# A change to a kernel

A Trainium2 kernel in Tile. Each change is traced through the code before it is run; then its result is given, and at the end why.

## The inputs

From the reference program:

~~~python
D_MODEL = 1024
BATCH = 1
SEQ = 1024
DEPTH = 2
N_EVEN = (DEPTH + 1) // 2
N_ODD = DEPTH // 2
Q_BLOCK = 128
RMS_EPS = 1e-6
NEG_INF = -1e30
FOX_HEADS = 8
FOX_HEAD_DIM = 64
FOX_WIDTH = FOX_HEADS * FOX_HEAD_DIM
FORGET_BIAS_MEAN = 3.0
MLA_HEADS = 8
MLA_NOPE_DIM = 64
MLA_ROPE_DIM = 32
MLA_V_DIM = 64
MLA_Q_RANK = 384
MLA_KV_RANK = 256
ROPE_THETA = 10000.0
EVEN_IN_WIDTH = 3 * FOX_WIDTH + FOX_HEADS + MLA_Q_RANK + MLA_KV_RANK + MLA_ROPE_DIM
EVEN_MIX_WIDTH = FOX_WIDTH + MLA_HEADS * MLA_V_DIM
DIFF_HEADS = 8
DIFF_HEAD_DIM = 64
DIFF_V_DIM = 2 * DIFF_HEAD_DIM
ODD_IN_WIDTH = 4 * DIFF_HEADS * DIFF_HEAD_DIM + DIFF_HEADS * DIFF_V_DIM
ODD_MIX_WIDTH = DIFF_HEADS * DIFF_V_DIM
D_FF = 2816
CONV_WIDTH = 3
kernel_name = 'hybrid_fox_mla_diffattn_convffn_trunk'
_drawn_inputs = setup_inputs
def setup_inputs(seed: int = 0) -> dict:
    key = jax.random.key(seed)
    ks = jax.random.split(key, 23)
    f32 = jnp.float32
    def nrm(k, shape, scale):
        return jax.random.normal(k, shape, f32) * scale
    def gain(k, shape):
        return 1.0 + nrm(k, shape, 0.1)
    return {
        'x': nrm(ks[0], (BATCH, SEQ, D_MODEL), 1.0),
        'norm_mix_pre': gain(ks[1], (DEPTH, D_MODEL)),
        'norm_mix_post': gain(ks[2], (DEPTH, D_MODEL)),
        'norm_ffn_pre': gain(ks[3], (DEPTH, D_MODEL)),
        'norm_ffn_post': gain(ks[4], (DEPTH, D_MODEL)),
        'even_w_in': nrm(ks[5], (N_EVEN, D_MODEL, EVEN_IN_WIDTH), D_MODEL ** -0.5),
        'even_b_forget': FORGET_BIAS_MEAN + nrm(ks[6], (N_EVEN, FOX_HEADS), 0.5),
        'even_q_norm': gain(ks[7], (N_EVEN, MLA_Q_RANK)),
        'even_w_uq': nrm(ks[8], (N_EVEN, MLA_Q_RANK, MLA_HEADS * (MLA_NOPE_DIM + MLA_ROPE_DIM)), MLA_Q_RANK ** -0.5),
        'even_kv_norm': gain(ks[9], (N_EVEN, MLA_KV_RANK)),
        'even_w_ukv': nrm(ks[10], (N_EVEN, MLA_KV_RANK, MLA_HEADS * (MLA_NOPE_DIM + MLA_V_DIM)), MLA_KV_RANK ** -0.5),
        'even_w_out': nrm(ks[11], (N_EVEN, EVEN_MIX_WIDTH, D_MODEL), EVEN_MIX_WIDTH ** -0.5),
        'odd_w_in': nrm(ks[12], (N_ODD, D_MODEL, ODD_IN_WIDTH), D_MODEL ** -0.5),
        'odd_lambda_q1': nrm(ks[13], (N_ODD, DIFF_HEAD_DIM), 0.1),
        'odd_lambda_k1': nrm(ks[14], (N_ODD, DIFF_HEAD_DIM), 0.1),
        'odd_lambda_q2': nrm(ks[15], (N_ODD, DIFF_HEAD_DIM), 0.1),
        'odd_lambda_k2': nrm(ks[16], (N_ODD, DIFF_HEAD_DIM), 0.1),
        'odd_subln': gain(ks[17], (N_ODD, DIFF_V_DIM)),
        'odd_w_out': nrm(ks[18], (N_ODD, ODD_MIX_WIDTH, D_MODEL), ODD_MIX_WIDTH ** -0.5),
        'ffn_w_up': nrm(ks[19], (DEPTH, D_MODEL, 2 * D_FF), D_MODEL ** -0.5),
        'ffn_conv_w': nrm(ks[20], (DEPTH, CONV_WIDTH, D_FF), CONV_WIDTH ** -0.5),
        'ffn_conv_b': nrm(ks[21], (DEPTH, D_FF), 0.02),
        'ffn_w_down': nrm(ks[22], (DEPTH, D_FF, D_MODEL), D_FF ** -0.5),
    }
def setup_inputs(seed=0):
    import zlib
    import numpy as np
    out = dict(_drawn_inputs(seed))
    spreads = {}
    factors = {'odd_lambda_k1': 2.951, 'ffn_conv_b': 3.415, 'odd_lambda_k2': 3.269}
    for name, (base, spread) in spreads.items():
        noise = np.random.default_rng([zlib.crc32(name.encode()), seed]).standard_normal(out[name].shape)
        drawn = base * np.exp(spread * noise) if base else spread * noise
        out[name] = jnp.asarray(drawn.astype(out[name].dtype))
    for name, factor in factors.items():
        out[name] = (out[name] * factor).astype(out[name].dtype)
    return out
~~~

## The kernel

This version passes the check below. Parts that the changes do not touch are left out, as marked.

~~~python
import math
from contextlib import ExitStack
from itertools import chain
import concourse.bass as bass
import concourse.tile as tile
from concourse import mybir
from concourse.masks import make_identity
from concourse._compat import with_exitstack
F32 = mybir.dt.float32
F32R = mybir.dt.float32r
I32 = mybir.dt.int32
BF16 = mybir.dt.bfloat16
AF = mybir.ActivationFunctionType
ALU = mybir.AluOpType
PSUM = bass.MemoryType.PSUM
DRAM = bass.MemoryType.DRAM
P = 128
S = 1024
D = 1024
KT = 8
FF = 2816
NF = 22
NP = 11
TAIL = 5
FOX_DENSE = (21, 21, 16, 16, 21, 21, 5, 13)
DIFF_DENSE = (29, 31, 28, 32, 30, 30, 28, 25)
GRAIN = 1
LAG = 8
NA = 2
PP = 1
WU = 16
VB = ("mm", "mm", "S", "S") * 2
LV = 1
AH = (1, 1)
VT = "Q"
SB = 4
P2T = "mm"
MLA_DENSE = (8, 8, 6, 6, 6, 7, 18, 18)
HALF = 512
EPS = 1e-6
BIG = 3.0e38
LAMBDA_INIT = 0.8 - 0.6 * math.exp(-0.3)
MLA_SCALE = 96.0 ** -0.5
C_CW = 0
C_CB = 132
C_SUB = 176
C_QN = 177
C_KVN = 180
C_BF = 182
NCOL = 183
def R(ap):
    return ap.bitcast(F32R)
@with_exitstack
def trunk(ctx: ExitStack, tc: tile.TileContext, a: dict):
    nc = tc.nc
    sb = ctx.enter_context(tc.tile_pool(name="sb", bufs=1))
    ps = ctx.enter_context(tc.tile_pool(name="ps", bufs=1, space=PSUM))
    dr = ctx.enter_context(tc.tile_pool(name="dr", bufs=1, space=DRAM))
    BUFS = dict(X=14, Q=18, T=6, raw=2, WL=8)
    SHAPE = dict(X=[P, 4, HALF], Q=[P, HALF], T=[P, 1024], raw=[P, 1024], WL=[P, HALF])
    cnt = [0]
    def nm(s):
        cnt[0] += 1
        return f"{s}{cnt[0]}"
    def buf(tag, name):
        return sb.tile(SHAPE[tag], F32, tag=tag, name=nm(name), bufs=BUFS[tag])
    PB = dict(S=2, mm=2, tr=3, pv=1)
    def bank(tag, n=HALF):
        return ps.tile([P, n], F32, tag=tag, name=nm("ps" + tag), bufs=PB[tag])
    def small(n, tag, bufs=SB):
        return sb.tile([P, n], F32, tag=tag, name=nm(tag), bufs=bufs)
    def ostage(name, n=256, bufs=1):
        return sb.tile([P, n], F32, tag="os" + name, name=nm("os" + name), bufs=bufs)
    ident = sb.tile([P, P], F32, tag="ident", name="ident")
    make_identity(nc, ident)
    ones = sb.tile([P, P], F32, tag="ones", name="ones")
    nc.vector.memset(ones, 1.0)
    epsc = sb.tile([P, 1], F32, tag="eps", name="eps")
    nc.vector.memset(epsc, EPS)
    cols = sb.tile([P, NCOL], F32, tag="cols", name="cols")
    maskd = sb.tile([P, P], F32, tag="maskd", name="maskd")
    warm = sb.tile([P, 1], F32, tag="warm", name="warm")
    nc.scalar.activation(warm, epsc, AF.Sqrt)
    clock = bank("pv", 256)
    for _ in range(WU):
        nc.tensor.matmul(clock[:, :P], ones, ones, start=True, stop=True)
    xd = [a["x"]] + [dr.tile([S, D], F32, tag=f"xd{i}", name=f"xd{i}") for i in range(3)] + [a["out"]]
    cn_d = dr.tile([5, P, S], F32, tag="cn_d", name="cn_d")
    kr_d = dr.tile([2, 32, S], F32, tag="kr_d", name="kr_d")
    cr_d = dr.tile([2, S], F32, tag="cr_d", name="cr_d")
    ck_d = dr.tile([8, S], F32, tag="ck_d", name="ck_d")
    oT_d = [dr.tile([2, 8, P, S], F32, tag=f"oT{i}", name=f"oT{i}") for i in range(2)]
    u_d = [{n: dr.tile([NP, P, HALF], F32, tag=f"u{n}{i}", name=f"u{n}{i}") for n in ("A11", "A12", "A22", "S1", "S2", "S3", "S4")}
           for i in range(2)]
    def split(raw, hi, lo, lo_eng=nc.gpsimd):
        nc.scalar.copy(R(hi), raw)
        lo_eng.tensor_tensor(R(lo), raw, hi, ALU.subtract)
    def wload(src, n, tag="WL", cw=HALF, lo_eng=nc.gpsimd):
        raw = buf("raw", "wraw")
        nc.sync.dma_start(raw[:, :n], src)
        res = []
        for c in range(0, n, cw):
            w = min(cw, n - c)
            hi, lo = buf(tag, "whi"), buf(tag, "wlo")
            split(raw[:, c:c + w], hi[:, :w], lo[:, :w], lo_eng)
            res.append((hi, lo))
        return res
    pace = dict(after=None, last=None, spent=0.0)
    behind = mybir.DependencyInfo(mybir.DependencyClass.NoSync, mybir.DependencyReason.DATA)
    def mm3(out, prods, first, last):
        n = len(prods)
        for j, (l, r) in enumerate(prods):
            ins = nc.tensor.matmul(out, R(l), R(r), start=first and j == 0, stop=last and j == n - 1).ins
            pace["spent"] += r.shape[-1] / 2400.0
            pace["last"] = ins
            if pace["after"] is not None:
                tc.add_manual_dep(ins, pace["after"].name, behind, reason="pace")
                pace["after"] = None
    def hl(w, x):
        (wh, wl), (xh, xl) = w, x
        return [(wh, xh), (wh, xl), (wl, xh)]
    def rstd_col(ss, scale, which):
        v, r, s = (small(1, n + which) for n in ("cv", "rr", "cs"))
        nc.scalar.activation(s, ss, AF.Sqrt, bias=epsc, scale=scale)
        nc.vector.tensor_scalar(v, ss, -0.5 * scale, -0.5 * EPS, ALU.mult, ALU.add)
        nc.vector.reciprocal(r, s)
        nc.vector.scalar_tensor_tensor(v, r, r, v, ALU.mult, ALU.mult)
        nc.vector.scalar_tensor_tensor(r, v, 1.5, r, ALU.add, ALU.mult)
        return r
    def rstd_newton(ss, scale, out, eps=None):
        n = ss.shape[1]
        v = small(8, "rv", 2)[:, :n]
        s = small(8, "rs", 2)[:, :n]
        if eps is None:
            nc.vector.tensor_scalar(v, ss, scale, EPS, ALU.mult, ALU.add)
        else:
            nc.vector.scalar_tensor_tensor(v, ss, scale, eps, ALU.mult, ALU.add)
        nc.vector.tensor_scalar(s.bitcast(I32), v.bitcast(I32), 1, None, ALU.arith_shift_right)
        nc.vector.tensor_scalar(out.bitcast(I32), s.bitcast(I32), -1.0, float(0x5F3759DF), ALU.mult, ALU.add)
        for _ in range(3):
            nc.vector.tensor_tensor(s, out, out, ALU.mult)
            nc.vector.tensor_tensor(s, s, v, ALU.mult)
            nc.vector.tensor_scalar(s, s, -0.5, 1.5, ALU.mult, ALU.add)
            nc.vector.tensor_tensor(out, out, s, ALU.mult)
    def gain_bc(src, t):
        nc.sync.dma_start(t, src.partition_broadcast(P))
        return t
    def xq_pair(tag):
        if tag == "T":
            return buf("T", "xr"), buf("T", "xn")
        xq = buf("X", "xq")
        return tuple(xq[:, 2 * i:2 * i + 2, :].rearrange("p a c -> p (a c)") for i in range(2))
    def x_load(m, xi, xq):
        nc.sync.dma_start(xq[0], xd[xi][m * P:(m + 1) * P, :])
    def post_early(n, src, g_post, junk):
        ss = small(1, "sse", 8)
        nc.scalar.activation(junk, src, AF.Square, accum_out=ss)
        nc.gpsimd.tensor_tensor(src, src, g_post[:, n * HALF:(n + 1) * HALF], ALU.mult)
        return ss
    def post_late(m, n, src, sse, early, g_post, xi, xq, pool, cut=False):
        xr, xn = xq
        cs, ce = (slice(i * HALF, (i + 1) * HALF) for i in (n, 1 - n))
        ss = small(1, "ssl")
        nc.scalar.activation(xn[:, cs], src, AF.Square, accum_out=ss)
        nc.vector.tensor_tensor(ss, ss, sse, ALU.add)
        r = rstd_col(ss, 1.0 / D, "post")
        nc.vector.scalar_tensor_tensor(xn[:, cs], src, r, g_post[:, cs], ALU.mult, ALU.mult)
        (nc.gpsimd if pool else nc.vector).tensor_tensor(xr[:, cs], xr[:, cs], xn[:, cs], ALU.add)
        nc.vector.scalar_tensor_tensor(xr[:, ce], early, r, xr[:, ce], ALU.mult, ALU.add)
        for c in (ce, cs) if cut else (slice(0, D),):
            nc.sync.dma_start(xd[xi + 1][m * P:(m + 1) * P, c], xr[:, c])
    def pre_norm_a(xq, g):
        xr, xn = xq
        ss = small(1, "ss1")
        nc.scalar.activation(xn, xr, AF.Square, accum_out=ss)
        r = rstd_col(ss, 1.0 / D, "pre")
        nc.vector.scalar_tensor_tensor(xn, xr, r, g, ALU.mult, ALU.mult)
    def pre_norm_b(xq, evac):
        xn = xq[1]
        for kg in range(2):
            tp = bank("tr")
            for k in range(4):
                nc.tensor.transpose(tp[:, k * P:(k + 1) * P], xn[:, (kg * 4 + k) * P:(kg * 4 + k + 1) * P], ident)
            evac(kg, tp.rearrange("p (k t) -> p k t", k=4))
    def hT_evac(hT, m):
        half, mo = m // 4, (m % 4) * P
        def go(kg, tv):
            if (half, kg, 0) not in hT:
                for j in range(2):
                    hT[half, kg, j] = buf("X", "hT")
            hi = hT[half, kg, 0][:, :, mo:mo + P]
            lo = hT[half, kg, 1][:, :, mo:mo + P]
            nc.scalar.copy(R(hi), tv)
            nc.vector.tensor_tensor(R(lo), tv, hi, ALU.subtract)
        return go
    def hk(hT, half, k, ts=slice(0, HALF)):
        return tuple(hT[half, k // 4, j][:, k % 4, ts] for j in range(2))
    def projT(w, hT, half, nk=KT, M=P, tag="mm"):
        out = bank(tag)
        for k in range(nk):
            wk = tuple(t[:, (k % 4) * M:(k % 4 + 1) * M] for t in w[k // 4])
            mm3(out[:M], hl(wk, hk(hT, half, k)), k == 0, k == nk - 1)
            if k % GRAIN == GRAIN - 1 and k < nk - 1:
                yield
        return out
    marks, ready = [], set()
    def run(g):
        while True:
            try:
                next(g)
            except StopIteration as e:
                return e.value
    def named(name, g):
        yield from g
        ready.add(name)
    def until(dense, *names):
        while not ready.issuperset(names):
            next(dense)
    def weave(head, dense, budget):
        spent = 0.0
        for part in head:
            marks.append(pace["last"])
            while spent < part * budget:
                t0, last = pace["spent"], pace["last"]
                pace["after"] = marks[-1 - LAG] if len(marks) > LAG else None
                end = next(dense, "end") == "end"
                pace["after"], pace["last"] = None, last
                spent += pace["spent"] - t0
                if end:
                    budget = 0.0
    def qk_pair(res, wq, wk, hT, qscale=0.125, steps=(("q", 1), ("q", 0), ("k", 1), ("k", 0))):
        res += [dict(q={}, x={}, k={}) for _ in range(2)]
        src, scales, w = dict(q=wq, k=wk), dict(q=qscale, k=1.0), {}
        for n, half in steps:
            scale = scales[n]
            if n not in w:
                w[n] = wload(src[n], 1024)
            o = yield from projT(w[n], hT, half)
            ta, tb = buf("Q", "qa"), buf("Q", "qb")
            nc.scalar.activation(R(ta[0:64]), o[0:64], AF.Copy, scale=scale)
            nc.scalar.activation(R(tb[64:128]), o[64:128], AF.Copy, scale=scale)
            nc.vector.scalar_tensor_tensor(R(ta[64:128]), o[0:64], scale, ta[0:64], ALU.mult, ALU.subtract)
            nc.vector.scalar_tensor_tensor(R(tb[0:64]), o[64:128], scale, tb[64:128], ALU.mult, ALU.subtract)
            res[0][n][half], res[1][n][half] = ta, tb
            for r in res if n == "q" else []:
                x = buf("Q", "qx")
                nc.sync.dma_start(x[0:64], r["q"][half][64:128])
                nc.sync.dma_start(x[64:128], r["q"][half][0:64])
                r["x"][half] = x
            yield
    def qk2(r, i, half, w):
        qs = slice((i % 4) * P, (i % 4 + 1) * P)
        k = r["k"][half][:, :w]
        return [(r["q"][i // 4][:, qs], k), (r["x"][i // 4][:, qs], k)]
    def scores(prods, i, t, bias, scale=-1.0, diag=None):
        W = (i + 1) * P
        mn = None
        for half in range(0, i // 4 + 1):
            c0, c1 = half * HALF, min(W, (half + 1) * HALF)
            sp = bank("S")
            mm3(sp[:, :c1 - c0], prods(half, c1 - c0), True, True)
            parts = [(c0, c1, bias)]
            if diag is not None and c1 == W:
                parts = [(c0, i * P, bias)] * (c0 < i * P) + [(i * P, W, diag)]
            for d0, d1, bb in parts:
                m2 = small(1, "mn")
                nc.vector.tensor_tensor_reduce(t[:, d0:d1], sp[:, d0 - c0:d1 - c0], bb[:, d0:d1], scale,
                                               BIG if mn is None else mn, ALU.add, ALU.min, m2)
                mn = m2
        return mn
    def softmax_exp(t, W, mn, l=None):
        l = small(1, "l") if l is None else l
        nc.scalar.activation(t[:, :W], t[:, :W], AF.Exp, bias=mn, scale=-1.0, accum_out=l)
        r = small(1, "linv")
        nc.vector.reciprocal(r, l)
        return r
    PTQ = {i: sb.tile([P, HALF], F32, tag=f"pt{i}", name=f"pt{i}") for i in range(2)}
    ptc = [0]
    def pt_slot():
        ptc[0] = (ptc[0] + 1) % 3
        if ptc[0] == 2:
            return PTQ[0], PTQ[1]
        q = PTQ["t"]
        return q[:, 2 * ptc[0], :], q[:, 2 * ptc[0] + 1, :]
    def p_transpose(pts, i0, kb):
        tp = bank("tr")
        first = {}
        c = 0
        for b in (kb, kb + 1):
            for qi in (0, 1):
                if b <= i0 + qi:
                    nc.tensor.transpose(tp[:, c:c + P], pts[qi][:, b * P:(b + 1) * P], ident)
                    first.setdefault(b, (c, qi))
                    c += P
        ph, pl = pt_slot()
        nc.scalar.copy(R(ph[:, :c]), tp[:, :c])
        nc.vector.tensor_tensor(R(pl[:, :c]), tp[:, :c], ph[:, :c], ALU.subtract)
        out = []
        for b in (kb, kb + 1):
            c0, qi = first[b]
            n = (2 - qi) * P
            out.append((b, ph[:, c0:c0 + n], pl[:, c0:c0 + n], qi * P))
        return out
    def pv64(pts, i0, vcols, up, oT, k, done):
        ov = bank("pv", 256)
        nb = i0 + 2
        for kb in range(0, nb, 2):
            for (b, hi, lo, c0) in p_transpose(pts, i0, kb):
                mm3(ov[:, c0:256], [(vcols(b), hi), (vcols(b), lo)], b == 0, b == nb - 1)
                done += (256 - c0) / 9216
            if kb + 2 < nb:
                yield done
        a0, b0 = (64, 0) if up else (0, 64)
        o = ostage("o", bufs=2)
        h, l = ostage("h"), ostage("l")
        ra, rb = slice(a0, a0 + 64), slice(b0, b0 + 64)
        nc.scalar.copy(o[ra], ov[rb])
# ... lines 318 to 320 left out
        qs = slice(i0 * P, i0 * P + 256)
        nc.sync.dma_start(oT[0, k, ra, qs], h[ra])
        nc.sync.dma_start(oT[1, k, ra, qs], l[ra])
        yield done
        return done
    ones_r = R(ones)
    def wo_load(w_src, k0, n, put):
        res = []
        for k in range(0, 4, 2):
            raw = buf("raw", "woraw")
            nc.sync.dma_start(raw.rearrange("p (k c) -> p k c", k=2),
                              w_src[k0 + k:k0 + k + 2, :, n * HALF:(n + 1) * HALF].rearrange("k p c -> p k c"))
            for i in range(2):
                hi, lo = put(k + i)
                split(raw[:, i * HALF:(i + 1) * HALF], hi, lo, nc.gpsimd if i else nc.vector)
                res.append((hi, lo))
        return res
    def oT_load(oT, kg, m):
        ts = []
        for j in range(2):
            t = buf("WL", "ot")
            nc.sync.dma_start(t.rearrange("p (k c) -> p k c", k=4),
                              oT[j, 4 * kg:4 * kg + 4, :, m * P:(m + 1) * P].rearrange("k p c -> p k c"))
            ts.append(t)
        return ts
    def wo_quads(w_src, k0, n):
        q = [buf("X", "wo") for _ in range(2)]
        return wo_load(w_src, k0, n, lambda k: (q[0][:, k, :], q[1][:, k, :]))
    def out_first(w_src, oT, part):
        w = [wo_quads(w_src, 0, n) for n in range(2)]
        for m in range(7, -1, -1):
            ot = oT_load(oT, 0, m)
            for n in range(2):
                if (m // 4, n) not in part:
                    part[m // 4, n] = buf("X", "opart")
                o = bank("mm")
                for k in range(4):
                    mm3(o, hl(tuple(t[:, k * P:(k + 1) * P] for t in ot), w[n][k]), k == 0, k == 3)
                    if k < 3:
                        yield
                nc.scalar.copy(part[m // 4, n][:, m % 4, :], o)
                yield
    def out_second(w_src, oT, part, fin_0, fin_e, fin_a, fin_b, ahead):
        w = [wo_load(w_src, 4, 0, lambda k: (buf("Q", "woh"), buf("Q", "wol"))), wo_quads(w_src, 4, 1)]
        ot = {m: oT_load(oT, 1, m) for m in (7, 6, 5)}
        fin_0(7)
        for m in range(7, -1, -1):
            if m >= 3:
                ot[m - 3] = oT_load(oT, 1, m - 3)
            if m:
                fin_0(m - 1)
            rows = []
            for n in range(2):
                o = bank("S" if n == 0 else "mm")
                r = part[m // 4, n][:, m % 4, :]
                for k in range(4):
                    mm3(o, hl(tuple(t[:, k * P:(k + 1) * P] for t in ot[m]), w[n][k]), k == 0, k == 3)
                nc.vector.tensor_tensor(r, r, o, ALU.add)
                rows.append(r)
                if n == 0:
                    fin_e(m, 0, r)
            fin_a(m, 1, rows[1], rows[0])
            if m == 0:
                ahead(0)
            if m < 7:
                fin_b(m + 1)
        ahead(1)
        fin_b(0)
    def ffn_in_evac(B, m):
        mo = (m % 4) * P
        def part(n, j=None):
            if n not in B:
                B[n] = [buf("X", n) for _ in range(1 if j is None else 2)]
            return B[n][j or 0][:, :, mo:mo + P]
        def tsplit(n, src):
            hi, lo = part(n, 0), part(n, 1)
            nc.scalar.copy(R(hi), src)
            nc.gpsimd.tensor_tensor(R(lo), src, hi, ALU.subtract)
        def psplit(n, tv):
            hi, lo = part(n, 0), part(n, 1)
            nc.scalar.copy(R(hi), tv)
            nc.vector.tensor_tensor(R(lo), tv, hi, ALU.subtract)
        def go(kg, tv):
            if m >= 4:
                b12 = part("T1f")
                if kg == 0:
                    nc.scalar.copy(b12, tv)
                else:
                    t3 = buf("WL", "t3")
                    t3v = t3.rearrange("p (k t) -> p k t", k=4)
                    nc.vector.tensor_tensor(t3v, tv, b12, ALU.subtract)
                    psplit("B22", tv)
                    tsplit("T3", t3v)
            elif kg == 0:
                t1 = part("T1f")
                nc.vector.tensor_tensor(t1, t1, tv, ALU.subtract)
                psplit("B11", tv)
                tsplit("T1", t1)
            else:
                psplit("B21", tv)
        return go
    def ffn_in_sums(B):
        t2 = B["T1f"][0]
        t4 = [buf("T", "t4f") for _ in range(2)]
        fl = lambda q, c: q[:, 2 * c:2 * c + 2, :].rearrange("p a c -> p (a c)")
        B["T2"] = [buf("X", "T2") for _ in range(2)]
        for c, eng in ((0, nc.vector), (1, nc.gpsimd)):
            t = fl(t2, c)
            eng.tensor_tensor(t, fl(B["B22"][0], c), t, ALU.subtract)
            eng.tensor_tensor(t, t, fl(B["B22"][1], c), ALU.add)
            split(t, fl(B["T2"][0], c), fl(B["T2"][1], c), eng)
        for c, eng in ((0, nc.vector), (1, nc.gpsimd)):
            eng.tensor_tensor(t4[c], fl(B["B21"][0], c), fl(t2, c), ALU.subtract)
            eng.tensor_tensor(t4[c], t4[c], fl(B["B21"][1], c), ALU.add)
        B["T4"] = [buf("X", "T4") for _ in range(2)]
        for c, eng in ((0, nc.vector), (1, nc.gpsimd)):
            split(t4[c], fl(B["T4"][0], c), fl(B["T4"][1], c), eng)
        return B
    def ffn_up(layer, H):
        prepped = {}
        def prep(f):
            rg, rv = buf("raw", "wg"), buf("raw", "wv")
            nc.sync.dma_start(rg, a["ffn_up"][layer, f, 0])
            nc.sync.dma_start(rv, a["ffn_up"][layer, f, 1])
            a11, a12, a21, a22 = rg[:, :HALF], rg[:, HALF:], rv[:, :HALF], rv[:, HALF:]
            s1, s2, s3, s4 = (buf("WL", "s") for _ in range(4))
            A = {}
            def sp(n, src, eng):
                hi, lo = buf("Q", n + "h"), buf("Q", n + "l")
                split(src, hi, lo, eng)
                A[n] = (hi, lo)
# ... lines 452 to 463 left out
        def prod(tag, A, B):
            o = bank(tag)
            for k in range(4):
                mm3(o, hl(tuple(t[:, k * P:(k + 1) * P] for t in A), tuple(t[:, k, :] for t in B)), k == 0, k == 3)
            return o
        def col(tap, f):
            c = C_CW + (layer * 3 + tap) * NF + f
            return cols[:, c:c + 1]
        def run_a(f):
            A = prepped[f]
            return prod("S", A["S4"], H["B22"]), prod("tr", A["S3"], H["T3"])
        def run_b(f, p3, p7):
            A = prepped.pop(f)
# ... lines 477 to 498 left out
        def spill(g, y1, y2):
            a11, a21, a12, a22 = y1[:, :HALF], y1[:, HALF:], y2[:, :HALF], y2[:, HALF:]
            t1, t2, t3, t4 = (buf("WL", "us") for _ in range(4))
            nc.gpsimd.tensor_tensor(t1, a21, a22, ALU.add)
            nc.gpsimd.tensor_tensor(t2, t1, a11, ALU.subtract)
            nc.gpsimd.tensor_tensor(t3, a11, a21, ALU.subtract)
            nc.gpsimd.tensor_tensor(t4, a12, t2, ALU.subtract)
            for n, t in (("A11", a11), ("A12", a12), ("A22", a22), ("S1", t1), ("S2", t2), ("S3", t3), ("S4", t4)):
                nc.sync.dma_start(u_d[layer][n][g], t)
# ... lines 508 to 533 left out
        for i, f in enumerate(order):
# ... lines 535 to 540 left out
            if i + 2 < NF:
                prep(order[i + 2])
    def ffn_down(layer, fin_e, fin_a, fin_b):
        wd = a["ffn_down"][layer]
        t3q = [buf("X", "dT") for _ in range(3)]
        t3 = lambda g: t3q[g // 4][:, g % 4, :]
        def bload(k, j, g, n):
            raw = buf("T", "wdraw")
            nc.sync.dma_start(raw[:, :n * HALF].rearrange("p (g c) -> p g c", g=n),
                              wd[k * NP + g:k * NP + g + n, :, j * HALF:(j + 1) * HALF].rearrange("g p c -> p g c"))
            return [raw[:, i * HALF:(i + 1) * HALF] for i in range(n)]
        def comb(dst, x, y, op):
            for d, xx, yy in zip(dst, x, y):
                nc.vector.tensor_tensor(d, xx, yy, op)
            return dst
# ... lines 556 to 572 left out
            def mul(mt, g, t):
                ah, al, bh, bl = t
                ms = slice(mt * P, (mt + 1) * P)
                mm3(banks[mt], hl((ah[:, ms], al[:, ms]), (bh, bl)), g == 0, g == NP - 1)
# ... lines 577 to 635 left out
    def xq_load(m):
        xq = xq_pair("X")
        nc.sync.dma_start(xq[0], xd[0][m * P:(m + 1) * P, :])
        return xq
# ... lines 640 to 655 left out
    def v_evac(V, m, o):
        half = m // 4
        for g in range(2):
            if (g, half) not in V:
                V[g, half] = buf("X", "V")
            vv = V[g, half][:, m % 4, :].rearrange("p (h c) -> p h c", h=4)
            ov = o[:, g * 256:(g + 1) * 256].rearrange("p (h c) -> p h c", h=4)
            nc.scalar.copy(R(vv[:, :, 0:64]), ov)
            nc.vector.tensor_tensor(R(vv[:, :, 64:128]), ov, vv[:, :, 0:64], ALU.subtract)
# ... lines 665 to 677 left out
    for half in range(2):
# ... lines 679 to 707 left out
        sc = bank("mm", 8)
# ... lines 709 to 728 left out
    def vblk(V, h):
        return lambda b: V[h // 4, b // 4][:, b % 4, (h % 4) * P:(h % 4 + 1) * P]
    def fox_head(h, r):
        nk = biasq[:, h % 2, :]
        nc.sync.dma_start(nk, ck_d[h].partition_broadcast(P))
        done = 0.0
        for j in (3, 2, 1, 0):
            pts = []
            for i in (2 * j, 2 * j + 1):
                W = (i + 1) * P
# ... lines 739 to 749 left out
    def projC(w, half, k0, nk, tag="mm"):
        out = bank(tag)
        for k in range(nk):
            mm3(out, hl(tuple(t[:, k * P:(k + 1) * P] for t in w), tuple(M["c"](k0 + k, half, j) for j in range(2))), k == 0, k == nk - 1)
        return out
# ... lines 755 to 759 left out
        rs = {}
# ... lines 761 to 778 left out
        for half in range(2):
# ... lines 780 to 789 left out
    def mla_v(g):
        wvm = wload(a["ukv_v"][g], 512)
        if True:
            for half in range(2):
                V = buf("X", "Vm")
                vm[g, half] = V
                for mp in range(2):
                    o = bank("mm")
                    for mi in range(2):
                        ms = slice((2 * mp + mi) * P, (2 * mp + mi + 1) * P)
                        for k in range(2):
                            mm3(o[:, mi * 256:(mi + 1) * 256],
                                hl(tuple(M["c"](3 + k, half, j)[:, ms] for j in range(2)),
                                   tuple(t[:, k * 256:(k + 1) * 256] for t in wvm[0])), k == 0, k == 1)
                    for mi in range(2):
# ... lines 805 to 809 left out
    def mla_qk(p):
        res = mqk[p]
        for n, src, k0, nk in (("q", a["uq"][p], 0, 3), ("k", a["ukv_k"][p], 3, 2)):
            w = wload(src, nk * P)[0]
            for half in (1, 0):
                cs = slice(half * HALF, (half + 1) * HALF)
                o = projC(w, half, k0, nk)
                for b, (rs, r0) in enumerate(((slice(0, 64), 64), (slice(64, 128), 32))):
                    t = [buf("Q", "mq") for _ in range(2)]
                    nc.scalar.copy(R(t[0][rs]), o[rs])
                    nc.vector.tensor_tensor(R(t[1][rs]), o[rs], t[0][rs], ALU.subtract)
                    h = 2 * p + b
                    for j in range(2):
                        if b:
                            nc.gpsimd.memset(t[j][0:32], 0.0)
                        if n == "q":
                            for y in range(2):
                                nc.sync.dma_start(t[j][r0 + 16 * y:r0 + 16 * y + 16], M["yr"][y][16 * h:16 * h + 16, 2 * half + j, :])
                        else:
                            nc.sync.dma_start(t[j][r0:r0 + 32], kr_d[j, :, cs])
                    res[b][n][half] = t
# ... lines 831 to 842 left out
    def mla_head(h, r):
        K = 96 if h % 2 == 0 else 128
        done = 0.0
        for j in (3, 2, 1, 0):
            pts = []
            for i in (2 * j, 2 * j + 1):
                W = (i + 1) * P
                t = buf("T", "t")
                qs = slice((i % 4) * P, (i % 4 + 1) * P)
                mn = scores(lambda half, w: hl(tuple(x[:K, qs] for x in r["q"][i // 4]), tuple(x[:K, :w] for x in r["k"][half])),
                            i, t, tmask[:, (7 - i) * P:], -MLA_SCALE)
                li = softmax_exp(t, W, mn)
                nc.gpsimd.tensor_scalar(t[:, :W], t[:, :W], li, 1.0, ALU.mult, ALU.mult)
                pts.append(t)
                done += W / 9216
                yield done
            done = yield from pv64(pts, 2 * j, vblk(vm, h), h % 2, oT_d[0], 4 + h // 2, done)
    part = {}
    dense = chain(named("v1", mla_v(1)), *(named(f"m{p}", mla_qk(p)) for p in range(1, 4)),
                  out_first(a["e_out"], oT_d[0], part))
    ready.add("m0")
    for h in range(8):
        until(dense, f"m{h // 2}", *(["v1"] if h == 4 else []))
        weave(mla_head(h, mqk[h // 2][h % 2]), dense, MLA_DENSE[h])
    def mixer_end(layer, w_src, oT, part):
        B, xqs, sse = {}, {}, {}
        gq = buf("X", "gains").rearrange("p (j a) c -> p j (a c)", j=2)
        gpost = gain_bc(a["g_mix_post"][layer], gq[:, 0, :])
        gpre = gain_bc(a["g_ffn_pre"][layer], gq[:, 1, :])
        def fin_0(m):
            xqs[m] = xq_pair("T")
            x_load(m, 2 * layer, xqs[m])
        def fin_e(m, n, src):
            sse[m] = post_early(n, src, gpost, xqs[m][1][:, :HALF])
        def fin_a(m, n, late, early):
            post_late(m, n, late, sse[m], early, gpost, 2 * layer, xqs[m], PP)
            pre_norm_a(xqs[m], gpre)
        def fin_b(m):
            pre_norm_b(xqs.pop(m), ffn_in_evac(B, m))
        up = ffn_up(layer, B)
        out_second(w_src, oT, part, fin_0, fin_e, fin_a, fin_b, lambda n: next(up))
        ffn_in_sums(B)
        run(up)
    def ffn_end(layer, last):
        hT = {}
        gq = buf("X", "gains").rearrange("p (j a) c -> p j (a c)", j=2)
        gpost = gain_bc(a["g_ffn_post"][layer], gq[:, 0, :])
        gpre = None if last else gain_bc(a["g_mix_pre"][layer + 1], gq[:, 1, :])
        xqs, sse = {}, {}
        def fin_e(m, n, src):
            sse[m] = post_early(n, src, gpost, ostage("o", bufs=2).bitcast(BF16))
        def fin_a(m, n, late, early):
            xqs[m] = xq_pair("X")
            x_load(m, 2 * layer + 1, xqs[m])
            post_late(m, n, late, sse[m], early, gpost, 2 * layer + 1, xqs[m], last, last)
            if not last:
                pre_norm_a(xqs[m], gpre)
        def fin_b(m):
            if not last:
                pre_norm_b(xqs.pop(m), hT_evac(hT, m))
        ffn_down(layer, fin_e, fin_a, fin_b)
        return hT
    run(dense)
    mixer_end(0, a["e_out"], oT_d[0], part)
    hT = ffn_end(0, False)
    lv = buf("T", "lv")
    nc.sync.dma_start(lv[:, 0:256], a["lamv"].partition_broadcast(P))
    ls = sb.tile([P, 4], F32, tag="ls", name="ls")
    for j in range(2):
        nc.vector.tensor_tensor(lv[:, 256 + 64 * j:320 + 64 * j], lv[:, 128 * j:128 * j + 64], lv[:, 128 * j + 64:128 * j + 128], ALU.mult)
        nc.vector.tensor_reduce(ls[:, j:j + 1], lv[:, 256 + 64 * j:320 + 64 * j], mybir.AxisListType.X, ALU.add)
    nc.scalar.activation(ls[:, 0:2], ls[:, 0:2], AF.Exp)
    nc.vector.tensor_tensor(ls[:, 2:3], ls[:, 1:2], ls[:, 0:1], ALU.subtract)
    nc.vector.tensor_scalar(ls[:, 2:3], ls[:, 2:3], -LAMBDA_INIT, None, ALU.add)
    nlam = ls[:, 2:3]
    nc.vector.tensor_scalar(ls[:, 3:4], cols[:, C_SUB:C_SUB + 1], 1.0 - LAMBDA_INIT, None, ALU.mult)
    subg = ls[:, 3:4]
    def diff_v(gr, tag="WL"):
        wv = []
        for kp in range(2):
            wv += wload(a["oin_v"][gr, kp], 1024, tag)
        V = dv[gr]
        for half in (0, 1):
            v = V[half] = buf("X", "vd")
            for mp in range(2):
                o = bank("mm")
                for mi in range(2):
                    ms = slice((2 * mp + mi) * P, (2 * mp + mi + 1) * P)
                    for k in range(KT):
                        wk = tuple(t[:, (k % 2) * 256:(k % 2 + 1) * 256] for t in wv[k // 2])
                        mm3(o[:, mi * 256:(mi + 1) * 256], hl(hk(hT, half, k, ms), wk), k == 0, k == KT - 1)
                        if k % (2 * GRAIN) == 2 * GRAIN - 1 and (mi == 0 or k < KT - 1):
                            yield
                ov = o.rearrange("p (m c) -> p m c", m=2)
                hi, lo = v[:, 2 * mp:2 * mp + 2, 0:256], v[:, 2 * mp:2 * mp + 2, 256:512]
                nc.scalar.copy(R(hi), ov)
                nc.vector.tensor_tensor(R(lo), ov, hi, ALU.subtract)
                if mp:
                    ready.add((gr, half))
                yield
    dv = [{} for _ in range(4)]
    dqk = [[] for _ in range(8)]
    diff_qk = lambda h: qk_pair(dqk[h], a["oin_T"][h], a["oin_T"][8 + h], hT, 0.125 * 2.0 ** (h + 1),
                               *([] if h else [(("q", 0), ("k", 0), ("q", 1), ("k", 1))]))
    def sub_a(h, half, o, l):
        sc = bank(SUBB, 4)
        for c in range(2):
            sq = ostage("hl"[c])
            nc.scalar.activation(sq, o[:, c * 256:(c + 1) * 256], AF.Square)
            for m in range(2):
                nc.tensor.matmul(sc[:, 2 * c + m:2 * c + m + 1], sq[:, m * P:(m + 1) * P], ones[:, 0:1], start=True, stop=True)
        r, rhl = small(8, "r8", 2)[:, :4], small(8, "rhl", 2)
        rh, rl = rhl[:, 0:4], rhl[:, 4:8]
        nc.vector.scalar_tensor_tensor(l, l, EPS, l, ALU.mult, ALU.mult)
        rstd_newton(sc, 1.0 / P, r, l)
        nc.vector.tensor_copy(R(rh), r)
        nc.vector.tensor_tensor(rl, r, rh, ALU.subtract)
        return lambda: sub_b(h, half, o, rh, rl)
    def sub_b(h, half, o, rh, rl):
        eng = nc.vector if h == 7 and LV else nc.gpsimd
        for c in range(2):
            dh, dl = ostage("h"), ostage("l")
            for m in range(2):
                ms, mc = slice(m * P, (m + 1) * P), slice(2 * c + m, 2 * c + m + 1)
                eng.tensor_scalar(R(dh[:, ms]), ident, rh[:, mc], 1.0, ALU.mult, ALU.mult)
                eng.tensor_scalar(R(dl[:, ms]), ident, rl[:, mc], 1.0, ALU.mult, ALU.mult)
            rb = bank(SUBB, 256)
            nc.tensor.matmul(rb, ones_r, R(dh), start=True, stop=False)
            nc.tensor.matmul(rb, ones_r, R(dl), start=False, stop=True)
            oc = o[:, c * 256:(c + 1) * 256]
            nc.vector.scalar_tensor_tensor(oc, oc, subg, rb, ALU.mult, ALU.mult)
            oh, ol = ostage("o", bufs=2), ostage("o", bufs=2)
            split(oc, oh, ol, eng)
            qs = slice(half * HALF + c * 256, half * HALF + (c + 1) * 256)
            nc.sync.dma_start(oT_d[1][0, h, :, qs], oh)
            nc.sync.dma_start(oT_d[1][1, h, :, qs], ol)
    def diff_head(h, maps, V, pend):
        hc = (h % 2) * P
        done, ls = 0.0, {}
        for j in (3, 2, 1, 0):
            i0 = 2 * j
            pts = []
            if j % 2:
                l1 = small(4, "l1")
            for i in (i0, i0 + 1):
                W = (i + 1) * P
                lc = l1[:, i % 4:i % 4 + 1]
                es = []
                for r in maps:
                    t = buf("T", "t")
                    mn = scores(lambda half, w: qk2(r, i, half, w), i, t, dist[:, (7 - i) * P:], -(2.0 ** -(h + 1)))
                    rs = softmax_exp(t, W, mn, None if es else lc)
                    es.append(t)
                    done += W / 18432
                    if len(es) < 2:
                        yield done
                f = small(1, "f")
                nc.vector.scalar_tensor_tensor(f, lc, nlam, rs, ALU.mult, ALU.mult)
                nc.vector.scalar_tensor_tensor(es[0][:, :W], es[1][:, :W], f, es[0][:, :W], ALU.mult, ALU.add)
                pts.append(es[0])
                yield done
            if pend:
                pend.append(pend.pop(0)())
                if pend[-1] is None:
                    pend.pop()
            ov = bank("pv", 256)
            nb = i0 + 2
            for kb in range(0, nb, 2):
                for (b, hi, lo, c0) in p_transpose(pts, i0, kb):
                    v = V[b // 4][:, b % 4, :]
                    mm3(ov[:, c0:256], hl((v[:, hc:hc + P], v[:, 256 + hc:256 + hc + P]), (hi, lo)), b == 0, b == nb - 1)
                    done += (256 - c0) / 9216
                if kb + 2 < nb:
                    yield done
            o = osub[:, j // 2, :]
            nc.scalar.copy(o[:, (j % 2) * 256:(j % 2 + 1) * 256], ov)
            if j % 2 == 0:
                pend.append(lambda h=h, j=j, o=o, l1=l1: sub_a(h, j // 2, o, l1))
            yield done
    values, maps = diff_v(0, VT), diff_qk(0)
    while (0, 0) not in ready:
        next(values)
    while not dqk[0] or 0 not in dqk[0][0]["k"]:
        next(maps)
    run(values)
    run(maps)
    PTQ["t"] = buf("X", "ptq")
    misc = buf("X", "distq")
    dist = misc[:, 0:2, :].rearrange("p a c -> p (a c)")
    osub = misc[:, 2:4, :]
    nc.sync.dma_start(dist, a["dist"])
    pend = []
    SUBB = "tr"
    part = {}
    dense = chain(*(named(f"d{n}", diff_qk(n)) if n < 8 else named(f"v{n - 8}", diff_v(n - 8)) for n in (1, 9, 2, 3, 10, 4, 5, 11, 6, 7)),
                  out_first(a["o_out"], oT_d[1], part))
    ready.update(("d0", "v0"))
    for h in range(8):
        until(dense, f"d{h}", f"v{h // 2}")
        weave(diff_head(h, dqk[h], dv[h // 2], pend), dense, DIFF_DENSE[h])
    pend.pop()()()
    run(dense)
    mixer_end(1, a["o_out"], oT_d[1], part)
    ffn_end(1, True)
def _layout(inp):
    import numpy as np
    f = np.float32
    c = np.ascontiguousarray
    def tiles(w, n, width=128):
        k = w.shape[0] // 128
        return c(w.reshape(k, 128, n, width).transpose(2, 1, 0, 3))
    def rows(w, per):
        k = w.shape[0] // 128
        return c(w.reshape(k // per, per, 128, w.shape[1]).transpose(0, 2, 1, 3))
    o = {}
    o["x"] = c(inp["x"].reshape(S, D))
    for name, src in (("g_mix_pre", "norm_mix_pre"), ("g_mix_post", "norm_mix_post"),
                      ("g_ffn_pre", "norm_ffn_pre"), ("g_ffn_post", "norm_ffn_post")):
        o[name] = c(inp[src])
    w = inp["even_w_in"][0]
    o["ein_T"] = tiles(np.concatenate([w[:, :1024], w[:, 1544:2184]], 1), 13).reshape(13, 128, 1024)
    kr = w[:, 2184:2216]
    misc = np.concatenate([kr, kr[:, 16:], kr[:, :16], w[:, 1536:1544]], 1)
    o["ein_misc"] = c(misc.reshape(8, 128, 72).transpose(1, 0, 2)).reshape(128, 576)
    o["ein_v"] = rows(w[:, 1024:1536], 2).reshape(4, 128, 1024)
    uq = inp["even_w_uq"][0].reshape(384, 8, 96)
    uq = np.concatenate([uq[:, :, :64].reshape(384, 512), uq[:, :, 64:80].reshape(384, 128), uq[:, :, 80:].reshape(384, 128)], 1)
    o["uq"] = tiles(uq, 6).reshape(6, 128, 384)
    ukv = inp["even_w_ukv"][0].reshape(256, 8, 128)
    o["ukv_k"] = tiles(c(ukv[:, :, :64]).reshape(256, 512), 4).reshape(4, 128, 256)
    o["ukv_v"] = tiles(c(ukv[:, :, 64:]).reshape(256, 512), 2, 256).reshape(2, 128, 512)
    o["e_out"] = c(inp["even_w_out"][0]).reshape(8, 128, 1024)
    o["o_out"] = c(inp["odd_w_out"][0]).reshape(8, 128, 1024)
    w = inp["odd_w_in"][0]
    o["oin_T"] = tiles(w[:, :2048], 16).reshape(16, 128, 1024)
    v = w[:, 2048:].reshape(2, 4, 128, 4, 256)
    o["oin_v"] = c(v.transpose(3, 0, 2, 1, 4)).reshape(4, 2, 128, 1024)
    up = inp["ffn_w_up"].reshape(2, 8, 128, 2, NF, 128)
    o["ffn_up"] = c(up.transpose(0, 4, 3, 2, 1, 5)).reshape(2, NF, 2, 128, 1024)
    o["ffn_down"] = c(inp["ffn_w_down"].reshape(2, NF, 128, 1024))
    cols = np.zeros((128, NCOL), f)
    cols[:, C_CW:C_CW + 132] = inp["ffn_conv_w"].reshape(2, 3, NF, 128).transpose(3, 0, 1, 2).reshape(128, 132)
    cols[:, C_CB:C_CB + 44] = inp["ffn_conv_b"].reshape(2, NF, 128).transpose(2, 0, 1).reshape(128, 44)
    cols[:, C_SUB] = inp["odd_subln"][0]
    cols[:, C_QN:C_QN + 3] = inp["even_q_norm"][0].reshape(3, 128).T
    cols[:, C_KVN:C_KVN + 2] = inp["even_kv_norm"][0].reshape(2, 128).T
    cols[:8, C_BF] = inp["even_b_forget"][0]
    o["cols"] = cols
    o["lamv"] = c(np.concatenate([inp["odd_lambda_q1"][0], inp["odd_lambda_k1"][0], inp["odd_lambda_q2"][0], inp["odd_lambda_k2"][0]]))
    inv = (f(10000.0) ** (-np.arange(0, 32, 2, dtype=f) / f(32))).astype(f)
    ang = (np.arange(S, dtype=f)[:, None] * inv[None, :]).astype(f)
    cos, sin = np.cos(ang).astype(f).T, np.sin(ang).astype(f).T
    o["rope_q"] = c(np.stack([np.tile(cos, (8, 1)), np.tile(sin, (8, 1))]))
    o["rope_k"] = c(np.concatenate([cos, cos, -sin, sin]))
    p_, j_ = np.arange(128)[:, None], np.arange(1024)[None, :]
    dist = (p_ + 896 - j_).astype(f)
    o["tmask"] = np.where(dist >= 0, f(0), f(-1e30)).astype(f)
    o["maskd"] = c(o["tmask"][:, 896:])
    o["dist"] = np.where(dist >= 0, -dist, f(-1e30)).astype(f)
    return o
def kernel(**inputs):
# ... lines 1104 to 1111 left out
    for name, arr in lay.items():
        arrays[f"in_{name}_dram"] = arr
        args[name] = nc.dram_tensor(f"in_{name}_dram", arr.shape, _mybir.dt.from_np(arr.dtype), kind="ExternalInput").ap()
    args["out"] = nc.dram_tensor("out_0_dram", (S, D), _mybir.dt.float32, kind="ExternalOutput").ap()
    with _tile.TileContext(nc, schedule_with_timeline_sim=True, auto_bufs=True) as tc:
        trunk(tc, args)
    r = _run(nc, [arrays], core_ids=[0])
    return r.results[0]["out_0_dram"].reshape(1, S, D)
~~~

## The check

Each version is built for the chip and then run in the instruction-level simulator with its race detector on. The run must end, and the outputs must be finite and agree with the reference within bounds. A version can fail by a data race, a semaphore race, a deadlock, NaN or inf, wrong values, a read of memory that it has not written, or a refusal by the build. The simulator fills memory that was never written with NaN and refuses most reads of bytes that still belong to an earlier tile. Tile gives a tile its slot at its first write; tiles of one tag take their slots in the order in which the code first writes them, while other ready work may be reordered; a deadlock over slots is found when the kernel is built. The race detector takes semaphore waits and drains, with what follows from them, as order. Queue order serves between TensorE's matmuls and transposes, except in the row-tile case below; on another engine it does not order a compute instruction's write after an earlier compute instruction's read, whatever the distance. It also counts as data races, when nothing orders them, two engines on one PSUM bank and 32-partition quadrant, reads included; two matmuls from different row tiles of one tiling mode into one bank and quadrant; and two Pool instructions in which different Q7 cores both read or both write the same 16 partitions, the cores being counted from each operand's start partition. A wait on an engine's compute instruction covers its earlier compute instructions. Most reads of SBUF or PSUM bytes last written under another tensor's name are refused, padding included.

## Change 1, to the kernel above

~~~diff
--- before.py
+++ after.py
@@ -139,9 +139,8 @@
         nc.vector.tensor_scalar(out.bitcast(I32), s.bitcast(I32), -1.0, float(0x5F3759DF), ALU.mult, ALU.add)
         for _ in range(3):
             nc.vector.tensor_tensor(s, out, out, ALU.mult)
-            nc.vector.tensor_tensor(s, s, v, ALU.mult)
-            nc.vector.tensor_scalar(s, s, -0.5, 1.5, ALU.mult, ALU.add)
-            nc.vector.tensor_tensor(out, out, s, ALU.mult)
+            nc.vector.scalar_tensor_tensor(s, s, -0.5, v, ALU.mult, ALU.mult)
+            nc.vector.scalar_tensor_tensor(out, s, 1.5, out, ALU.add, ALU.mult)
     def gain_bc(src, t):
         nc.sync.dma_start(t, src.partition_broadcast(P))
         return t
@@ -269,8 +268,11 @@
                 mn = m2
         return mn
     def softmax_exp(t, W, mn, l=None):
-        l = small(1, "l") if l is None else l
+        inv = l is None
+        l = small(1, "l") if inv else l
         nc.scalar.activation(t[:, :W], t[:, :W], AF.Exp, bias=mn, scale=-1.0, accum_out=l)
+        if not inv:
+            return None
         r = small(1, "linv")
         nc.vector.reciprocal(r, l)
         return r
@@ -360,12 +362,12 @@
                         yield
                 nc.scalar.copy(part[m // 4, n][:, m % 4, :], o)
                 yield
-    def out_second(w_src, oT, part, fin_0, fin_e, fin_a, fin_b, ahead):
+    def out_second(w_src, oT, part, fin_0, fin_e, fin_a, fin_b, ahead, rest):
         w = [wo_load(w_src, 4, 0, lambda k: (buf("Q", "woh"), buf("Q", "wol"))), wo_quads(w_src, 4, 1)]
         ot = {m: oT_load(oT, 1, m) for m in (7, 6, 5)}
         fin_0(7)
         for m in range(7, -1, -1):
-            if m >= 3:
+            if m >= 3 and m < 7:
                 ot[m - 3] = oT_load(oT, 1, m - 3)
             if m:
                 fin_0(m - 1)
@@ -380,6 +382,10 @@
                 if n == 0:
                     fin_e(m, 0, r)
             fin_a(m, 1, rows[1], rows[0])
+            if m == 7:
+                if rest:
+                    rest()
+                ot[4] = oT_load(oT, 1, 4)
             if m == 0:
                 ahead(0)
             if m < 7:
@@ -864,7 +870,7 @@
     for h in range(8):
         until(dense, f"m{h // 2}", *(["v1"] if h == 4 else []))
         weave(mla_head(h, mqk[h // 2][h % 2]), dense, MLA_DENSE[h])
-    def mixer_end(layer, w_src, oT, part):
+    def mixer_end(layer, w_src, oT, part, rest=None):
         B, xqs, sse = {}, {}, {}
         gq = buf("X", "gains").rearrange("p (j a) c -> p j (a c)", j=2)
         gpost = gain_bc(a["g_mix_post"][layer], gq[:, 0, :])
@@ -880,7 +886,7 @@
         def fin_b(m):
             pre_norm_b(xqs.pop(m), ffn_in_evac(B, m))
         up = ffn_up(layer, B)
-        out_second(w_src, oT, part, fin_0, fin_e, fin_a, fin_b, lambda n: next(up))
+        out_second(w_src, oT, part, fin_0, fin_e, fin_a, fin_b, lambda n: next(up), rest)
         ffn_in_sums(B)
         run(up)
     def ffn_end(layer, last):
@@ -944,20 +950,25 @@
     dqk = [[] for _ in range(8)]
     diff_qk = lambda h: qk_pair(dqk[h], a["oin_T"][h], a["oin_T"][8 + h], hT, 0.125 * 2.0 ** (h + 1),
                                *([] if h else [(("q", 0), ("k", 0), ("q", 1), ("k", 1))]))
-    def sub_a(h, half, o, l):
-        sc = bank(SUBB, 4)
-        for c in range(2):
-            sq = ostage("hl"[c])
-            nc.scalar.activation(sq, o[:, c * 256:(c + 1) * 256], AF.Square)
-            for m in range(2):
-                nc.tensor.matmul(sc[:, 2 * c + m:2 * c + m + 1], sq[:, m * P:(m + 1) * P], ones[:, 0:1], start=True, stop=True)
-        r, rhl = small(8, "r8", 2)[:, :4], small(8, "rhl", 2)
-        rh, rl = rhl[:, 0:4], rhl[:, 4:8]
+    def sub_a(h, halves, l):
+        n = len(halves)
+        sc = bank(SUBB, 4 * n)
+        for i, half in enumerate(halves):
+            for c in range(2):
+                sq = ostage("hl"[c])
+                nc.scalar.activation(sq, osub[:, half, c * 256:(c + 1) * 256], AF.Square)
+                for m in range(2):
+                    b = 4 * i + 2 * c + m
+                    nc.tensor.matmul(sc[:, b:b + 1], sq[:, m * P:(m + 1) * P], ones[:, 0:1], start=True, stop=True)
+        r, rhl = small(8, "r8", 2)[:, :4 * n], small(16, "rhl", 2)
+        rh, rl = rhl[:, :4 * n], rhl[:, 8:8 + 4 * n]
+        l = l[:, 4 * halves[0]:4 * halves[0] + 4 * n]
         nc.vector.scalar_tensor_tensor(l, l, EPS, l, ALU.mult, ALU.mult)
         rstd_newton(sc, 1.0 / P, r, l)
         nc.vector.tensor_copy(R(rh), r)
         nc.vector.tensor_tensor(rl, r, rh, ALU.subtract)
-        return lambda: sub_b(h, half, o, rh, rl)
+        return [lambda i=i, half=half: sub_b(h, half, osub[:, half, :], rh[:, 4 * i:4 * i + 4], rl[:, 4 * i:4 * i + 4])
+                for i, half in reversed(list(enumerate(halves)))]
     def sub_b(h, half, o, rh, rl):
         eng = nc.vector if h == 7 and LV else nc.gpsimd
         for c in range(2):
@@ -978,15 +989,13 @@
             nc.sync.dma_start(oT_d[1][1, h, :, qs], ol)
     def diff_head(h, maps, V, pend):
         hc = (h % 2) * P
-        done, ls = 0.0, {}
+        done, l1s = 0.0, small(8, "l1", 2)
         for j in (3, 2, 1, 0):
             i0 = 2 * j
             pts = []
-            if j % 2:
-                l1 = small(4, "l1")
             for i in (i0, i0 + 1):
                 W = (i + 1) * P
-                lc = l1[:, i % 4:i % 4 + 1]
+                lc = l1s[:, i:i + 1]
                 es = []
                 for r in maps:
                     t = buf("T", "t")
@@ -997,17 +1006,17 @@
                     if len(es) < 2:
                         yield done
                 f = small(1, "f")
-                nc.vector.scalar_tensor_tensor(f, lc, nlam, rs, ALU.mult, ALU.mult)
+                nc.vector.tensor_scalar(f, rs, lc, nlam, ALU.mult, ALU.mult)
                 nc.vector.scalar_tensor_tensor(es[0][:, :W], es[1][:, :W], f, es[0][:, :W], ALU.mult, ALU.add)
                 pts.append(es[0])
                 yield done
             if pend:
-                pend.append(pend.pop(0)())
-                if pend[-1] is None:
-                    pend.pop()
+                pend[:0] = pend.pop(0)() or []
             ov = bank("pv", 256)
             nb = i0 + 2
             for kb in range(0, nb, 2):
+                if j == 3 and kb == 4 and pend:
+                    pend.pop(0)()
                 for (b, hi, lo, c0) in p_transpose(pts, i0, kb):
                     v = V[b // 4][:, b % 4, :]
                     mm3(ov[:, c0:256], hl((v[:, hc:hc + P], v[:, 256 + hc:256 + hc + P]), (hi, lo)), b == 0, b == nb - 1)
@@ -1016,8 +1025,10 @@
                     yield done
             o = osub[:, j // 2, :]
             nc.scalar.copy(o[:, (j % 2) * 256:(j % 2 + 1) * 256], ov)
-            if j % 2 == 0:
-                pend.append(lambda h=h, j=j, o=o, l1=l1: sub_a(h, j // 2, o, l1))
+            if h == 7 and j % 2 == 0:
+                pend.append(lambda half=j // 2: sub_a(h, [half], l1s))
+            elif j == 0:
+                pend.append(lambda: sub_a(h, [0, 1], l1s))
             yield done
     values, maps = diff_v(0, VT), diff_qk(0)
     while (0, 0) not in ready:
@@ -1040,9 +1051,11 @@
     for h in range(8):
         until(dense, f"d{h}", f"v{h // 2}")
         weave(diff_head(h, dqk[h], dv[h // 2], pend), dense, DIFF_DENSE[h])
-    pend.pop()()()
+    def rest():
+        while pend:
+            pend[:0] = pend.pop(0)() or []
     run(dense)
-    mixer_end(1, a["o_out"], oT_d[1], part)
+    mixer_end(1, a["o_out"], oT_d[1], part, rest)
     ffn_end(1, True)
 def _layout(inp):
     import numpy as np
~~~

### Trace

1. The diff, hunk by hunk.
   - `rstd_newton`: three ops per round become two `scalar_tensor_tensor` on `s`, `v`, `out`.
   - `softmax_exp`: with `l` given it returns None and writes no `linv`.
   - `out_second`: new `rest`; the `ot[4]` load (two WL tiles) moves after `fin_a` of m=7.
   - `mixer_end`: passes `rest`.
   - `sub_a`: takes `halves`; bank `tr` of 4n columns, `rhl` 16 wide, returns a list of closures.
   - `diff_head`: one `l1` tile of 8 columns with bufs 2; `f` through `tensor_scalar`; new `pend` handling and an extra pop at j=3, kb=4.
   - The tail: `pend.pop()()()` becomes `rest`, called inside layer 1's `out_second`.

2. Newton. The old round is s=out², s=s·v, s=-0.5s+1.5, out=out·s. The new one is s=(out²·-0.5)·v, then out=(s+1.5)·out. The algebra matches. All operands are fp32 SBUF starting at partition 0, and the in-place writes touch the same elements they read. Tile orders the chained VectorE ops, whose same-engine read-after-write does need a semaphore by the Trainium skill's VectorE page.

3. Who consumes a None from `softmax_exp`? In `diff_head`, `None if es else lc` passes `lc` for the first map, so `rs` is None there; the second map passes None and `rs` is a real reciprocal. `f` is formed after the loop over two maps, so it uses the second. `mla_head` passes no `l`. The call in `fox_head` is among lines left out; nothing is guessed about it. `f = rs*lc*nlam` equals the old product. The two pointer scalars `lc` and `nlam` are both fp32, which satisfies the Trainium skill's rule in the VectorE page that two [P,1] scalars share a dtype.

4. Column indices. `lc = l1s[:, i:i+1]` with i from 0 to 7. `sub_a` writes sc column b=4i+2c+m from osub columns c*256+m*128 of `half`, which is query block 4*half+2c+m. For halves [0,1], n=2: b runs 0..7 and l is columns 0:8, so block equals column. For [1]: b is 0..3, l is 4:8. For [0]: l is 0:4. `rhl` is 16 wide: rh is 0:8, rl is 8:16 at n=2, and 0:4, 8:12 at n=1. `sub_b` gets slices of four at 4i and uses 2c+m in 0..3. `r8`, `rv` and `rs` are 8 wide and n=ss.shape[1]=8 fits. All columns read were written.

5. PSUM. Eight single-column matmuls with start=True go into one bank. Does a later start destroy an earlier column? The Trainium skill's PSUM page says `first_mm` clears bits over the bank and not data, and none of these accumulates afterwards. VectorE reads `sc` under Tile's dependencies. In `scalar_tensor_tensor(v, ss, scale, eps)` only `ss` is in PSUM.

6. `pend` run by hand.
   - h=0: empty until j=0, which appends `sub_a(0,[0,1])`.
   - h=1, j=3: `pend[:0] = pend.pop(0)() or []` evaluates the right side first, so pend=[sub_b half 1, sub_b half 0] because of `reversed`. At kb=4 (nb=8, kb=0,2,4,6) half 1 is popped. j=2 pops half 0. j=1 finds it empty; j=0 appends again.
   - h=7: j=3 and j=2 finish head 6; j=2's end appends `sub_a(7,[1])`; j=1 runs it, giving [sub_b half 1]; j=0 runs that, then appends `sub_a(7,[0])`.
   - After the loop one item remains. `rest` runs `sub_a`, inserts the single `sub_b` half 0, runs it, gets None, and ends.
   `h` and `l1s` are locals of each generator, so the late lambdas see the right head.

7. Is `osub` overwritten before its deferred use? Half 1 is next written by `nc.scalar.copy` at the end of j=3; both `sub_a` and `sub_b` of the previous half 1 stand before it in the code (kb=4). Half 0 is next written at the end of j=1; `sub_b` half 0 runs at j=2. Each reader precedes the overwriter, and Tile orders the write after the read.

8. `l1` with two buffers. Head h+1's tile is first written at its j=3, while head h's tile is last used in `sub_a` at that same j=3. Head h+2's tile needs head h's slot a whole head later. No cycle. For head 7, the in-place op on columns 4:8 and the accumulator writes to 0:4 do not overlap.

9. Does out_second read `oT_d[1]` before it is written? `oT_load(oT, 1, m)` takes heads 4 to 7, columns m*128. Loads for m=7,6,5 precede `rest` and cover 640..1023, half 1 (512..1023); head 7's half 1 was stored at j=0. `ot[4]` covers 512..639, also half 1. `ot[3]` (384..511), the first of half 0, is loaded at m=6, after `rest` stored head 7's half 0. Heads 4 to 6 were finished by step 6. `out_first` reads heads 0 to 3: head 3's last store is at h=4, j=2, where the old queue also ended it, but `dense` must not reach `out_first` before that. It stands behind d7 and v11 in the chain, with `mm3` cost bounded by DIFF_DENSE; half 0's finishing point is unchanged, so the latest store a load needs is no later than before.

10. `ot` bookkeeping. Before m=7: 7,6,5. After: 4. m=6 loads 3, m=5 loads 2, m=4 loads 1, m=3 loads 0. Every m is loaded before use. WL holds 6 tiles, then 8; ot[3] waits for ot[7], whose matmuls are earlier. The same holds in layer 0, where `rest` is None.

11. Slot deadlock from the longer life of `misc` (tag X, 14 slots)? Before `rest` the X tiles of `mixer_end` are gains and two wo quads. Live then: part 4, misc 1, gains 1, wo 2, at most 8, plus dying `ptq`, V and out_first weights, none of which waits on `rest`. The B tiles start at `fin_b(7)` in m=6, after `rest`. `rest` itself takes only `tr`, `os*` and small tags. Nothing earlier in code order holds those while waiting on it.

12. Deadlock inside a head at kb=4? `sub_b` takes two `tr` banks, each freed by VectorE's update of `oc`; `ov` is in `pv` and stays open across it, in another bank. `osh`/`osl` have one buffer: four `sq` tiles in turn each wait only for instructions already issued, and `dh`/`dl` follow. The operands needed exist already. The chain runs forward.

13. Space: `l1` goes from 4×16 to 2×32 bytes, `rhl` grows by 64 bytes; too small to sum.

14. Weighing. No step found a fault. The riskiest new access is the deferred store of head 7's half 0 against the early `ot` loads; it closes because `ot[4]` still lies in half 1 and `ot[3]` is loaded at m=6 after `rest()`. Residual doubt lies in unprinted `fox_head` lines and slot scheduling. The forecast is a pass.

Verdict before the run: it passes the check (chance of passing: 89 in 100).

### Result

The version passed the check. It also gave the right result on a Trainium2 chip.

## Why change 1 passed

A near version produced NaN or inf:

~~~text
NonfiniteError: oT1_101 has 16384 nan elements, 25%
~~~

From that version to this one:

~~~diff
--- before.py
+++ after.py
@@ -969,5 +969,5 @@
         nc.vector.tensor_tensor(rl, r, rh, ALU.subtract)
         return [lambda i=i, half=half: sub_b(h, half, osub[:, half, :], rh[:, 4 * i:4 * i + 4], rl[:, 4 * i:4 * i + 4])
-                for i, half in enumerate(halves)]
+                for i, half in reversed(list(enumerate(halves)))]
     def sub_b(h, half, o, rh, rl):
         eng = nc.vector if h == 7 and LV else nc.gpsimd
@@ -1052,5 +1052,4 @@
         until(dense, f"d{h}", f"v{h // 2}")
         weave(diff_head(h, dqk[h], dv[h // 2], pend), dense, DIFF_DENSE[h])
-    pend.pop(0)()
     def rest():
         while pend:
~~~

The pass rests on two points of the deferred queue. Head 7 leaves `sub_a(7,[0])` in `pend`, and `sub_a` itself stores nothing: it returns closures that run `sub_b`. `rest` keeps them through `pend[:0] = pend.pop(0)() or []`, so `sub_b` stores head 7's columns 0 to 511 after `fin_a` of m=7. `ot[4]` needs only columns 512 to 639, and `ot[3]`, the first load of half 0, comes at m=6.

The near version's `pend.pop(0)()` ran `sub_a` and threw its list away. `rest` then found an empty queue, and that half of head 7 was never stored. The message fits: each DMA of an `oT_load` reads 4 × 128 × 128 = 65536 elements, and one missing head is 16384, or 25%. The first such load is likely m=3; the message does not name it.

The other hunk guards a second place. Without `reversed`, half 1's `sub_b` would run at j=2, after j=3's copy had overwritten columns 256 to 511 of `osub[:, 1, :]`. That would give heads 0 to 6 wrong values, and head 7 too, since head 6's `sub_b` updates `oc` in place (not run by itself). The rule, from the code, is that each call of a deferred step, down to its last closure, must be run before its own output is loaded or its own source rewritten; unwritten memory reading as NaN is a rule of the check.

The trace in hindsight. The forecast was right. Step 6 decided it by running `rest` to the final `sub_b`, with step 7 on `osub` and step 9 on the `ot` loads.

Step 9 has one false inference: "the latest store a load needs is no later than before". `out_first` starts at m=7, in half 1, and head 3's half 1 store moved from h=3, j=0 to h=4, j=3; only half 0 stayed at h=4, j=2. The position of `out_first` behind `d7` in `dense` was named, but its budget was not counted. The step's `v11` is also a slip: the chain names entry 11 `v3`.

The call in `fox_head` rested on left-out lines. The pass settles that doubt and the one on slot scheduling.

To carry over. When a change turns a deferred call into one that returns a list of further calls, run every drain point by hand to the last closure, and compare each one with the next overwrite of its source and the first load of its output.
